# A change to a kernel

A Trainium2 kernel in Tile. Each change is traced through the code before it is run; then its result is given, and at the end why.

## The inputs

From the reference program:

~~~python
D_MODEL = 1024
BATCH = 1
SEQ = 1024
DEPTH = 2
DEC_BATCH = 8
DEC_SEQ = 1
PAST_LEN = 4096
PAGE_SIZE = 128
N_META = 16
N_A_LAYERS = DEPTH // 2
N_B_LAYERS = DEPTH - N_A_LAYERS
NORM_EPS = 1e-6
GDN_HEADS = 8
GDN_DK = 128
GDN_DV = 128
GDN_CONV = 4
GDN_CHUNK = 64
GDN_KEY = GDN_HEADS * GDN_DK
GDN_VAL = GDN_HEADS * GDN_DV
GDN_QKV = 2 * GDN_KEY + GDN_VAL
GDN_IN = GDN_QKV + GDN_VAL + 2 * GDN_HEADS
MLA_HEADS = 8
MLA_Q_LORA = 384
MLA_KV_LORA = 256
MLA_NOPE = 128
MLA_ROPE = 64
MLA_V = 128
MLA_SCALE = 1.0 / math.sqrt(MLA_NOPE + MLA_ROPE)
ROPE_THETA = 10000.0
Q_BLOCK = 128
D_FF = 2816
FFN_CONV = 3
kernel_name = 'yoco_gdn_mla_convffn_step'
~~~

The reference program's inputs, by name, type and shape:

~~~text
x_prompt: float32 [1, 1024, 1024]
x_sample: float32 [8, 1, 1024]
state_delta_S: float32 [1, 8, 8, 128, 128]
state_delta_conv: float32 [1, 8, 3, 3072]
state_ffn_conv: float32 [2, 8, 2, 5632]
cache_kv_latent: float32 [320, 128, 256]
cache_k_rope: float32 [320, 128, 64]
page_table: int32 [8, 32]
meta_tokens: float32 [16, 1024]
a_norm_pre: float32 [1, 1024]
a_norm_post: float32 [1, 1024]
a_w_in: float32 [1, 1024, 4112]
a_conv_w: float32 [1, 4, 3072]
a_log: float32 [1, 8]
a_dt_bias: float32 [1, 8]
a_out_norm: float32 [1, 128]
a_w_out: float32 [1, 1024, 1024]
kv_norm: float32 [1024]
kv_w_a: float32 [1024, 320]
kv_a_norm: float32 [256]
kv_w_uk: float32 [256, 8, 128]
kv_w_uv: float32 [256, 8, 128]
b_norm_pre: float32 [1, 1024]
b_norm_post: float32 [1, 1024]
b_w_q_a: float32 [1, 1024, 384]
b_q_a_norm: float32 [1, 384]
b_w_q_b: float32 [1, 384, 1536]
b_w_out: float32 [1, 1024, 1024]
f_norm_pre: float32 [2, 1024]
f_norm_post: float32 [2, 1024]
f_w_up: float32 [2, 1024, 5632]
f_conv_w: float32 [2, 3, 5632]
f_conv_b: float32 [2, 5632]
f_w_down: float32 [2, 2816, 1024]
~~~

## The kernel

This version passes the check below. Parts that the changes do not touch are left out, as marked.

~~~python
import heapq
import math
from contextlib import ExitStack
import numpy as np
import concourse.bass as bass
import concourse.tile as tile
from concourse import mybir
from concourse._compat import with_exitstack
F32 = mybir.dt.float32
F32R = mybir.dt.float32r
I32 = mybir.dt.int32
AF = mybir.ActivationFunctionType
ALU = mybir.AluOpType
AX = mybir.AxisListType
PSUM = bass.MemoryType.PSUM
DRAM = bass.MemoryType.DRAM
P = 128
D = 1024
KT = D // P
NS = 8
NM = 16
SEQ = 1024
NP = NM + SEQ
T = NS + NP
CH = [(0, 280), (280, 384), (664, 384)]
ORD = (1, 2, 0)
BLK = [(0, 24)] + [(24 + 128 * i, 128) for i in range(8)]
EPS = 1e-6
H = 8
QKV = 3072
C = 116
NCK = 9
PADT = C * NCK
FF = 2816
NFT = FF // P
KVL = 256
ROPE = 64
QL = 384
PAST = 4096
PAGE = 128
CA = 0.4
CA0 = 0.65
CL = 1.25
RL = 0.65
TA = 1.1
TB = 2.0
TX = 1.0
TY = 1.7
LAG = 2
HA = 0.9
HB = 0.01
PTB = 4
SCALE = 1.0 / math.sqrt(192.0)
DKS = 128 ** -0.5
@with_exitstack
def tile_step(ctx: ExitStack, tc: tile.TileContext, I, O, stop=None):
    nc = tc.nc
    V, A, G, PE, SP = nc.vector, nc.scalar, nc.gpsimd, nc.tensor, nc.sync
    def bc(ap, shape):
        while len(ap.shape) < len(shape):
            ap = ap.unsqueeze(len(ap.shape))
        return ap.to_broadcast(shape)
    cp = ctx.enter_context(tc.tile_pool(name="const", bufs=1))
    xs_ = {}
# ... lines 65 to 75 stand in the diff
        xp = es.enter_context(tc.tile_pool(name="acc", bufs=1, side="right", reuse_waits="tile"))
        xs_["acc"] = es
        return [xp.tile([P, KT, n], F32, name=f"acc{c}") for c, (_, n) in enumerate(CH)]
    dp = ctx.enter_context(tc.tile_pool(name="scratch", bufs=1, space=DRAM))
    wg = ctx.enter_context(tc.tile_pool(name="w", bufs=2, side="right"))
    ug = ctx.enter_context(tc.tile_pool(name="u", bufs=3, side="right"))
    mg = ctx.enter_context(tc.tile_pool(name="mm", bufs=2, space=PSUM))
    def utile(nm):
        return ug.tile([P, 388], F32, tag="u", name=nm)
    def mtile(nm):
        return mg.tile([P, 512], F32, tag="mm", name=nm)
    epst = cp.tile([P, 1], F32, name="epst")
    G.memset(epst, EPS)
    def rsqrt(dst, src, scale, n=P):
        A.activation(dst, src, AF.Ln, bias=epst[:n], scale=scale)
        A.activation(dst, dst, AF.Exp, scale=-0.5)
    ident = cp.tile([P, P], F32, name="ident")
    SP.dma_start(ident, I["c_ident"])
    ones = cp.tile([P, P], F32, name="ones")
    G.memset(ones, 1.0)
    xh, xl = open_x("xa", ORD)
    x_d = dp.tile([P, KT, T], F32, name="x_d")
    RS = cp.tile([P, T], F32, name="RS")
    vec = cp.tile([P, 80], F32, name="vec")
    vcol = {}
    fcv = cp.tile([P, 2, 4, 2 * NFT], F32, name="fcv")
    acv = cp.tile([P, 96], F32, name="acv")
    def load_tokens(xt, bi):
        if bi == 0:
            SP.dma_start(xt[0:NS, :], I["x_sample"].rearrange("b o d -> (b o) d"))
            SP.dma_start(xt[NS:NS + NM, :], I["meta_tokens"])
        else:
            SP.dma_start(xt, I["x_prompt"][0, 128 * (bi - 1):128 * bi, :])
    def act_set():
        tc.keep_in_program_order(A.preload_act_table_set("natural_log_exp_and_others"))
    def silu(*ts):
        for t in ts:
            A.activation(t, t, AF.Silu)
        act_set()
    def vc(nm, k=0):
        return vec[:, vcol[nm] + k:vcol[nm] + k + 1]
    def wsplit(pool, st, kt, m, fold, tag, out=None):
        if fold is not None:
            fo = vec[:, vcol[fold]:vcol[fold] + kt]
            G.tensor_tensor(st, st, bc(fo, [P, kt, m]), op=ALU.mult)
        if out is None:
            hi = pool.tile([P, KT * P], F32R, tag=tag + "h", name="wh")
            lo = pool.tile([P, KT * P], F32R, tag=tag + "l", name="wl")
        else:
            hi, lo = out(), out()
        hi, lo = (t[:, :kt * m].rearrange("p (k m) -> p k m", k=kt) for t in (hi, lo))
        A.copy(hi, st)
        V.tensor_tensor(lo, st, hi, op=ALU.subtract)
        return hi, lo
    def wprep(pool, src, kt, m, fold=None, tag="w", out=None):
        st = pool.tile([P, KT * P], F32, tag=tag + "s", name="ws", bufs=1)[:, :kt * m].rearrange("p (k m) -> p k m", k=kt)
# ... lines 132 to 139 left out
    def prep(n):
        if n < len(tiles) and n not in prepped:
            h, ti = tiles[n]
            col = 1024 * ti + P * h
            prepped[n] = wprep(wg, I["a_w_in"][0, :, col:col + P].rearrange("(k p) m -> p k m", p=P), KT, P, fold="a_pre")
    A.preload_act_table_set("natural_log_exp_and_others")
    with tc.tile_pool(name="init", bufs=2, reuse_waits="tile") as ip, \
            tc.tile_pool(name="initps", bufs=2, space=PSUM, reuse_waits="tile") as ipp:
        rows = ip.tile([P, P], F32, name="rows", bufs=1)
        arow = ip.tile([96, P], F32, name="arow", bufs=1)
        def params(spec, conv):
            r0 = r = 8 if len(vcol) else 0
            for nm, ap, k in spec:
                A.dma_start(rows[r:r + k, :], ap.rearrange("(k p) -> k p", p=P))
                vcol[nm] = r
# ... lines 155 to 158 left out
            PE.transpose(pt[:, 0, :r], rows[:r, :], ident[:r, :r])
            V.tensor_copy(vec[:, r0:r], pt[:, 0, r0:r])
            if conv:
                PE.transpose(pt[:, 1, :96], arow, ident[:96, :96])
                V.tensor_copy(acv, pt[:, 1, :96])
        for bi, (t0, n) in enumerate(BLK):
            xt = ip.tile([P, D], F32, name="xt", bufs=4)
            load_tokens(xt, bi)
            if bi == 1:
                params([("a_pre", I["a_norm_pre"][0], 8)], False)
                prep(0)
            elif bi == 2:
                prep(1)
            elif bi == 8:
# ... lines 173 to 179 left out
            sqt = ip.tile([P, D], F32, name="sqt", bufs=1)
            ss = ip.tile([P, 1], F32, name="ss")
            A.activation(sqt[:n], xt[:n], AF.Square, accum_out=ss[:n])
            rsqrt(ss[:n], ss[:n], 1.0 / D, n)
            V.tensor_scalar(xt[:n], xt[:n], ss[:n], None, op0=ALU.mult)
            c = [i for i, (a, m) in enumerate(CH) if a <= t0 < a + m][0]
            o = t0 - CH[c][0]
            for hf in range(2):
                px = ipp.tile([P, 4, P], F32, name="px", bufs=4)
                for k in range(4):
                    PE.transpose(px[:, k, :n], xt[:n, (4 * hf + k) * P:(4 * hf + k + 1) * P], ident[:n, :n])
                (V.tensor_copy if hf and bi % 2 else A.copy)(xh[c][:, 4 * hf:4 * hf + 4, o:o + n], px[:, :, :n])
                V.tensor_tensor(xl[c][:, 4 * hf:4 * hf + 4, o:o + n], px[:, :, :n],
                                xh[c][:, 4 * hf:4 * hf + 4, o:o + n], op=ALU.subtract)
    def mm3(ps, wh, wl, ah, al, start, stop):
        PE.matmul(ps, wh, ah, start=start, stop=False)
        PE.matmul(ps, wh, al, start=False, stop=False)
        PE.matmul(ps, wl, ah, start=False, stop=stop)
    def proj(ps, wh, wl, c):
        for k in range(KT):
            mm3(ps, wh[:, k, :], wl[:, k, :], xh[c][:, k, :], xl[c][:, k, :], k == 0, k == KT - 1)
    def stat(pp, aps, n, dst, dim):
        sm = utile("st_sum")
        for k, a in enumerate(aps):
            sq = utile("st_sq") if k else sm
            A.activation(sq[:, :n], a, AF.Square)
            if k:
                V.tensor_tensor(sm[:, :n], sm[:, :n], sq[:, :n], op=ALU.add)
        ps = pp("st_ps")
        PE.matmul(ps[:, :n], ones, sm[:, :n], start=True, stop=True)
        rsqrt(dst, ps[:, :n], 1.0 / dim)
    def boundary(pp, wide, c, wname, split=True, store=False, defer=False):
        t0, n = CH[c]
        a_ = acc[c]
        def pair(t):
            return t[:, :2 * n].rearrange("p (a b) -> p a b", a=2)
        def add_sq(sm, k):
            sq = wide("sq") if k else sm
            A.activation(pair(sq), a_[:, k:k + 2, :], AF.Square)
            if k:
                V.tensor_tensor(sm[:, :2 * n], sm[:, :2 * n], sq[:, :2 * n], op=ALU.add)
        def finish(sm, out, ahead):
            ps = pp("st_ps")
            with tc.high_priority(ahead):
                for j in range(2):
                    i = PE.matmul(ps[:, :n], ones, sm[:, j * n:j * n + n], start=(j == 0), stop=(j == 1))
                    if not ahead:
                        tc.keep_in_program_order(i)
            rsqrt(out, ps[:, :n], 1.0 / D)
        def residual(k):
            ts = wide("xr")
            ts = [(pair(ts[0]), slice(k, k + 2))] if len(ts) == 1 else [(t[:, :n], k + j) for j, t in enumerate(ts)]
            for t, ks in ts:
                SP.dma_start(t, x_d[:, ks, t0:t0 + n])
# ... lines 234 to 236 left out
        for k in range(0, KT, 2):
            add_sq(sm, k)
        finish(sm, r[:, :n], 2000)
        for k in range(0, KT, 2):
            res = residual(k)
            V.tensor_tensor(a_[:, k:k + 2, :], a_[:, k:k + 2, :], r[:, :n].unsqueeze(1).to_broadcast([P, 2, n]), op=ALU.mult)
            for j in range(2):
                V.scalar_tensor_tensor(a_[:, k + j, :], a_[:, k + j, :], vc(wname, k + j), res[j],
                                       op0=ALU.mult, op1=ALU.add)
# ... lines 246 to 248 left out
        for k in range(0, KT, 2):
            A.copy(xh[c][:, k:k + 2, :], a_[:, k:k + 2, :])
            add_sq(sm, k)
            G.tensor_tensor(xl[c][:, k:k + 2, :], a_[:, k:k + 2, :], xh[c][:, k:k + 2, :], op=ALU.subtract)
            if store:
                SP.dma_start(x_d[:, k:k + 2, t0:t0 + n], a_[:, k:k + 2, :])
# ... lines 255 to 257 left out
    def outp(w, src_d, groups, pool, p0, p1, first=False, skip=0, ob=4):
        def span(c):
            t0, n = CH[c]
            return (t0, n, 0) if c else (t0 + skip, n - skip, skip)
        def prep(g):
            return [wprep(wg, w[P * h:P * h + P, :].rearrange("p (k m) -> p k m", m=P), KT, P, out=out) for h, out in g]
# ... lines 264 to 266 left out
        for gi, g in enumerate(groups):
            ws = nxt or prep(g)
            dq = (p1 - p0) * len(g) / tot
            for ci, c in enumerate(ORD):
                t0, n, s = span(c)
                yield q0 + dq * ci / 3.0
                hl = []
                for h, _ in g:
                    t = utile("of")
                    SP.dma_start(t[:, :n], src_d[h][:, t0:t0 + n])
                    oh, ol = (pool.tile([P, 384], F32R, tag="og" + x, name="og" + x, bufs=ob)[:, :n] for x in "hl")
                    A.copy(oh, t[:, :n])
                    V.tensor_tensor(ol, t[:, :n], oh, op=ALU.subtract)
                    hl.append((oh, ol))
                for m in range(KT):
                    yield q0 + dq * (8 * ci + m) / 24.0
                    ps = mtile("psop")
                    for i in range(len(g)):
                        mm3(ps[:, :n], ws[i][0][:, m, :], ws[i][1][:, m, :], hl[i][0], hl[i][1], i == 0, i == len(g) - 1)
                    a = acc[c][:, m, s:]
                    if first and gi == 0:
                        A.copy(a, ps[:, :n])
                    else:
                        V.tensor_tensor(a, a, ps[:, :n], op=ALU.add)
# ... lines 291 to 293 left out
    def dump(nm):
        with tc.tile_pool(name="dump", bufs=1) as pool:
            for c, (t0, n) in enumerate(CH):
                tt = pool.tile([P, KT, 384], F32, name="dumpt")
                V.tensor_tensor(tt[:, :, :n], xh[c], xl[c], op=ALU.add)
                SP.dma_start(O[nm][:, :, t0:t0 + n], tt[:, :, :n])
# ... lines 300 to 307 left out
    es = ExitStack()
    gp = es.enter_context(tc.tile_pool(name="gconst", bufs=1, reuse_waits="tile"))
    psA = es.enter_context(tc.tile_pool(name="gps", bufs=3, space=PSUM, reuse_waits="tile"))
    psS = es.enter_context(tc.tile_pool(name="gsq", bufs=2, space=PSUM, reuse_waits="tile"))
    psB = es.enter_context(tc.tile_pool(name="gso", bufs=1, space=PSUM, reuse_waits="tile"))
# ... lines 313 to 330 left out
    zp = es.enter_context(tc.tile_pool(name="gz", bufs=1, reuse_waits="tile"))
    hp = es.enter_context(tc.tile_pool(name="ghead", bufs=1, reuse_waits="tile"))
    rp = es.enter_context(tc.tile_pool(name="ggrp", bufs=2, reuse_waits="tile"))
    for g in range(6):
        srow = hp.tile([24, 512], F32, tag="Kh", name="srow", bufs=2)
        SP.dma_start(srow, I["state_delta_conv"][0, :, :, 512 * g:512 * g + 512].rearrange("s r c -> (s r) c"))
        ps = psA.tile([P, 512], F32, tag="g", name="psst")
        for j in range(4):
            PE.transpose(ps[:, 24 * j:24 * j + 24], srow[:, P * j:P * j + P], ident[:24, :24])
        V.tensor_copy(stT[:, 4 * g:4 * g + 4, :], ps[:, :96].rearrange("p (a b) -> p a b", b=24))
    SP.dma_start(O["s_delta_conv"][0, :, 0:2, :], I["state_delta_conv"][0, :, 1:3, :])
    def gates():
# ... lines 343 to 360 left out
        wh, wl = wprep(wg, I["a_w_in"][0, :, 4096:4112].rearrange("(k p) m -> p k m", p=P), KT, 16, fold="a_pre",
                       out=lambda: hp.tile([P, KT * 16], F32R, tag="E", name="wab", bufs=2))
        for c, (t0, n) in enumerate(CH):
            yield 0.25 + 0.15 * c
            ps = psA.tile([P, 512], F32, tag="g", name="psab")
            proj(ps[:16, :n], wh, wl, c)
            A.copy(abT[:, t0:t0 + n], ps[:16, :n])
        def softplus_g(g, x, tmp):
# ... lines 369 to 371 left out
            V.tensor_scalar(tmp, tmp, 1.0, None, op0=ALU.add)
            A.activation(tmp, tmp, AF.Ln)
            V.scalar_tensor_tensor(g, x, 0.0, tmp, op0=ALU.max, op1=ALU.add)
        yield 0.6
        gt = gtile(1)
        ps = psA.tile([P, NCK, 16], F32, tag="g", name="psabt")
        for k in range(NCK):
            PE.transpose(ps[:C, k, :], abT[:, NS + C * k:NS + C * k + C], ident[:16, :16])
        ps8 = psA.tile([P, 16], F32, tag="g", name="psab8")
        PE.transpose(ps8[:NS, :], abT[:, 0:NS], ident[:16, :16])
        xa = gtile(2)
        tmp = gtile(3)
        V.tensor_tensor(xa, ps[:C, :, 0:8], dtb[:C].unsqueeze(1).to_broadcast([C, NCK, H]), op=ALU.add)
        softplus_g(gt, xa, tmp)
        V.tensor_tensor(gt, gt, nea[:C].unsqueeze(1).to_broadcast([C, NCK, H]), op=ALU.mult)
        V.tensor_tensor(gt, gt, gmask, op=ALU.mult)
        x8 = part(304, NS, H)
        t8 = part(312, NS, H)
        V.tensor_tensor(x8, ps8[:NS, 0:8], dtb[:NS], op=ALU.add)
# ... lines 391 to 400 left out
        PE.matmul(ps1[:C], ones[:C, :C], gt, start=True, stop=True)
# ... lines 402 to 404 left out
        for t, x in ((bt, ps[:C, :, 8:16]), (be8, ps8[:NS, 8:16])):
            A.activation(t, x, AF.Exp, scale=-1.0)
            V.tensor_scalar(t, t, 1.0, None, op0=ALU.add)
            V.reciprocal(t, t)
        V.tensor_scalar(nbt, bt, -1.0, None, op0=ALU.mult)
        ps = psA.tile([P, C], F32, tag="g", name="psgct")
        PE.transpose(ps[:NCK * H, :], gc.rearrange("c k h -> c (k h)"), ident[:C, :C])
# ... lines 412 to 414 left out
    def late_params():
        for l in range(2):
            for j in range(4):
# ... lines 418 to 422 left out
                PE.transpose(pt, frow, ident[:2 * NFT, :2 * NFT])
                V.tensor_copy(fcv[:, l, j, :], pt)
    live = {}
    def inproj(n0, n1, p0, p1):
# ... lines 427 to 429 left out
        for i, (n, c) in enumerate(units):
# ... lines 431 to 433 left out
            t0, m = CH[c]
# ... lines 435 to 448 left out
            wh, wl, y, last = live[n]
            ps = mtile("psu")
            proj(ps[:, :m], wh, wl, c)
            if c == 0:
                prep(n + 1)
            if ti == 3:
                A.copy(y[:, t0:t0 + m], ps[:, :m])
# ... lines 456 to 460 left out
            if c == 0:
# ... lines 462 to 465 left out
                A.copy(u[:, 35:35 + m - NS], ps[:, NS:m])
                G.tensor_copy(cs[:, ti, 0:8], us[:, :, 3])
                L, o = 32 + m - NS, 0
            else:
                G.tensor_copy(u[:, 0:3], last)
                A.copy(u[:, 3:3 + m], ps[:, :m])
                L, o = m, 24 + t0
            last = u[:, L:L + 3]
            live[n] = wh, wl, y, last
            if c == 2:
                G.tensor_copy(cs[:, ti, 8:11], last)
            A.activation(y[:, o:o + L], u[:, 0:L], AF.Copy, scale=acv[:, tl:tl + 1])
            for j in range(1, 4):
                V.scalar_tensor_tensor(y[:, o:o + L], u[:, j:j + L], acv[:, 24 * j + tl:24 * j + tl + 1], y[:, o:o + L],
                                       op0=ALU.mult, op1=ALU.add)
# ... lines 481 to 485 left out
    def sum_sq(dst, ps, g):
        sq = rp.tile([C, P], F32, tag="sq", name="sq")
        for i in range(3):
            A.activation(sq, ps[:C, i, :], AF.Square, accum_out=dst[:, 3 * g + i:3 * g + i + 1])
    def chunks(h, p0, p1):
# ... lines 491 to 496 left out
        U = hp.tile([C, NCK, C], F32, tag="U", name="U", bufs=2)
# ... lines 498 to 536 left out
        for b, (b0, b1) in enumerate(BB):
            SP.dma_start(u4[b, :b1 - b0, :, :b1 - b0], U[b0:b1, :, b0:b1])
# ... lines 539 to 545 left out
        for g in range(3):
# ... lines 547 to 549 left out
            for i in range(3):
                PE.transpose(ps[:C, i, :], ck(qt, 3 * g + i), ident)
# ... lines 552 to 560 left out
        rsqrt(frq, ssq, 1.0, C)
        V.tensor_scalar(frq, frq, DKS, None, op0=ALU.mult)
        V.tensor_tensor(frq2, frq, frq, op=ALU.mult)
        yield pos(0.45)
        ps = psA.tile([P, 3, P], F32, tag="g", name="pscs")
        for ti in range(3):
            PE.transpose(ps[:11, ti, :], hd["cs"][:, ti, :], ident)
        csT = rp.tile([11, 3, P], F32, tag="qkv8", name="csT")
        A.copy(csT, ps[:11])
        SP.dma_start(O["s_delta_conv"][0, :, 2, :].rearrange("s (t c) -> s t c", t=3)[:, :, P * h:P * h + P], csT[0:8])
        SP.dma_start(O["p_delta_conv"][0, 0].rearrange("s (t c) -> s t c", t=3)[:, :, P * h:P * h + P], csT[8:11])
        ps = psA.tile([P, 3, P], F32, tag="g", name="psq8")
        for i, t in enumerate((qt, kt, vt)):
            PE.transpose(ps[:NS, i, :], t[:, 0:29:4], ident)
        qkv8 = hd["qkv8"] = rp.tile([NS, 3, P], F32, tag="qkv8", name="qkv8")
        A.copy(qkv8, ps[:NS])
# ... lines 577 to 588 left out
        for b, (b0, b1) in enumerate(BB):
            SP.dma_start(X[b0:b1, :, b0:b1], x4[b, :b1 - b0, :, :b1 - b0])
# ... lines 591 to 596 left out
        for g in range(3):
# ... lines 598 to 604 left out
            A.copy(R[g][32:64, :, 0:32], psr[g][32:64, :, 0:32])
            A.copy(R[g][96:C, :, 0:32], psr[g][96:C, :, 0:32])
# ... lines 607 to 619 left out
        for g in range(3):
            ps = psA.tile([P, 3, P], F32, tag="g", name="psv")
            for i in range(3):
                PE.transpose(ps[:C, i, :], ck(vt, 3 * g + i), ident)
            A.copy(Vt[:, 3 * g:3 * g + 3, :], ps[:C])
        for g in range(3):
# ... lines 626 to 630 left out
            A.copy(R[g][64:C], psr[g][64:C])
# ... lines 632 to 640 left out
        for g in range(3):
# ... lines 642 to 653 left out
            A.copy(wT[:, gs, :], ps)
    def recur(h, p0, p1):
# ... lines 656 to 663 left out
        for g in range(3):
            gs = slice(3 * g, 3 * g + 3)
            pso = psB.tile([P, 3, P], F32, tag="o", name="pso")
            for i in range(3):
# ... lines 668 to 671 left out
                else:
# ... lines 673 to 676 left out
                    V.scalar_tensor_tensor(vn, p1_[:C, :], nbt[:, k, h:h + 1], uB[:, k, :], op0=ALU.mult, op1=ALU.add)
# ... lines 678 to 681 left out
                if S is None:
                    A.copy(Sn, p2)
                else:
                    V.scalar_tensor_tensor(Sn, S, egl[:, k:k + 1], p2, op0=ALU.mult, op1=ALU.add)
# ... lines 686 to 688 left out
            for i in range(3):
                A.activation(sq, pso[:C, i, :], AF.Square, accum_out=f[:, i:i + 1])
            V.tensor_tensor(f, f, frq2[:, gs], op=ALU.mult)
            rsqrt(f, f, 1.0 / P, C)
# ... lines 693 to 696 left out
            for i in range(3):
                PE.transpose(ps[:, C * i:C * i + C], on[:, i, :], ident[:C, :C])
# ... lines 699 to 701 left out
            V.scalar_tensor_tensor(og[:, :n], ps[:, :n], vc("a_out"), hd["z"][:, o0:o0 + n], op0=ALU.mult, op1=ALU.mult)
            SP.dma_start(og_d[h][:, o0:o0 + n], og[:, :n])
        SP.dma_start(O["p_delta_S"][0, 0, h], S)
# ... lines 705 to 707 left out
        for i in range(2):
            A.activation(sq[:, i, :], qkv8[:, i, :], AF.Square, accum_out=s2[:, i:i + 1])
        rsqrt(s2, s2, 1.0, NS)
# ... lines 711 to 713 left out
        ps = psB.tile([P, 2, NS], F32, tag="o", name="ps8t")
        for i in range(2):
            PE.transpose(ps[:, i, :], qkv8[:, i, :], ident[:NS, :NS])
# ... lines 717 to 723 left out
        V.scalar_tensor_tensor(vn, p8[0:NS, :], neg8[:, h:h + 1], qkv8[:, 2, :], op0=ALU.mult, op1=ALU.add)
# ... lines 725 to 730 left out
        A.activation(o8, p8[32:32 + NS, :], AF.Copy)
# ... lines 732 to 734 left out
        V.tensor_reduce(qk, sq[:, 0, :], axis=AX.X, op=ALU.add)
        V.scalar_tensor_tensor(o8, vn, qk, o8, op0=ALU.mult, op1=ALU.add)
        A.activation(sq[:, 0, :], o8, AF.Square, accum_out=qk)
        rsqrt(qk, qk, 1.0 / P, NS)
        V.tensor_scalar(o8, o8, qk, None, op0=ALU.mult)
        yield pos(0.85)
        ps = psB.tile([P, NS], F32, tag="o", name="pso8")
        PE.transpose(ps, o8, ident[:NS, :NS])
        og8 = rp.tile([P, NS], F32, tag="og8", name="og8")
        V.scalar_tensor_tensor(og8, ps, vc("a_out"), hd["z"][:, 0:NS], op0=ALU.mult, op1=ALU.mult)
        SP.dma_start(og_d[h][:, 0:NS], og8)
        for s in range(NS):
# ... lines 747 to 749 left out
            V.scalar_tensor_tensor(Ss[:, s, :], Ss[:, s, :], egB[:, s, h:h + 1], vr[:, s, :], op0=ALU.mult, op1=ALU.add)
        SP.dma_start(O["s_delta_S"][0, :, h].rearrange("s k v -> k s v"), Ss)
    def merge(*streams):
        q = []
        for i, g in enumerate(streams):
# ... lines 755 to 762 left out
    def tail_a(p0, p1):
        nonlocal acc, ogp
        yield p0
        xs_["es"].close()
        acc = open_acc()
        ogp = esr.enter_context(tc.tile_pool(name="ogt", bufs=4, side="right", reuse_waits="tile"))
        yield from outp(w, og_d, (((0, None), (1, None)), ((2, wxt), (3, wxt))), ogp, p0, p1, True)
    def wxt():
        return ogp.tile([P, D], F32R, tag="wx", name="wx", bufs=4)
# ... lines 772 to 774 left out
    def tail_b(p0, p1):
        for bi, (t0, n) in enumerate(BLK):
            yield p0 + (p1 - p0) * bi / 9
            xt = hp.tile([P, D], F32, tag="U", name="xt", bufs=2)
            load_tokens(xt, bi)
            for k0 in range(0, KT, 3):
                q = min(3, KT - k0)
                px = psA.tile([P, 3, P], F32, tag="g", name="pxr")
                for k in range(q):
                    PE.transpose(px[:, k, :n], xt[:n, (k0 + k) * P:(k0 + k + 1) * P], ident[:n, :n])
                xo = rp.tile([P, 3, P], F32, tag="KG", name="xo")
                A.copy(xo[:, :q, :n], px[:, :q, :n])
                SP.dma_start(x_d[:, k0:k0 + q, t0:t0 + n], xo[:, :q, :n])
    acc = ogp = None
# ... lines 789 to 798 left out
    if stop == "og":
        esr.close()
        xs_["acc"].close()
        es.close()
        for h in range(H):
            SP.dma_start(O["dbg"][h], og_d[h])
# ... lines 805 to 807 left out
    es.close()
    xh, xl = open_x("xf")
    def boundaries(wname):
        with ExitStack() as es:
            bp = es.enter_context(tc.tile_pool(name="bnd", bufs=1, reuse_waits="tile"))
            xp = es.enter_context(tc.tile_pool(name="bxr", bufs=2, reuse_waits="tile"))
            stp = es.enter_context(tc.tile_pool(name="bst", bufs=2, space=PSUM, reuse_waits="tile"))
            def wide(nm):
                if nm == "xr":
                    return [xp.tile([P, 768], F32, tag=nm, name=nm)]
                return bp.tile([P, 768], F32, tag=nm, name=nm, bufs=1 if nm[1].isdigit() else 2)
            for c in ORD:
                boundary(lambda nm: stp.tile([P, 512], F32, tag="st", name=nm), wide, c, wname, store=True)
    boundaries("a_post")
    if stop == "xa":
        dump("dbg")
        xs_["es"].close()
        xs_["acc"].close()
        return
    def ffn(l, last):
        GR = 2
        NG = NFT // GR
        with ExitStack() as es:
            def pool(nm, bufs, **kw):
                return es.enter_context(tc.tile_pool(name=nm, bufs=bufs, reuse_waits="tile", **kw))
# ... lines 833 to 836 left out
            sp = pool("fs", 2)
            dnp = pool("fdn", 4, space=PSUM)
            stp = pool("fst", 2, space=PSUM)
            LW = 24 + NP
            stT = fp.tile([P, 2 * NFT, 16], F32, name="fstT")
            for g in range(0, 2 * NFT, 8):
# ... lines 843 to 845 left out
                ps = stp.tile([P, 512], F32, tag="tr", name="fpst")
                for j in range(q):
                    PE.transpose(ps[:, 16 * j:16 * j + 16], srow[:, P * j:P * j + P], ident[:16, :16])
                V.tensor_copy(stT[:, g:g + q, :], ps[:, :16 * q].rearrange("p (a b) -> p a b", b=16))
            SP.dma_start(O["s_ffn_conv"][l, :, 0, :], I["state_ffn_conv"][l, :, 1, :])
            def up_begin(tl):
                wh, wl = wprep(wg, I["f_w_up"][l, :, P * tl:P * tl + P].rearrange("(k p) m -> p k m", p=P), KT, P,
# ... lines 853 to 857 left out
                return wh, wl, u, us
            def up_mm(st, c, first=False):
                wh, wl, u, us = st
                t0, n = CH[c]
                ps = mtile("fps")
                proj(ps[:, :n], wh, wl, c)
                if first and c:
                    a = u[:, 18 + t0:18 + t0 + n]
                    A.copy(a, ps[:, :n])
# ... lines 867 to 873 left out
            def up_end(st, tl, cs, slot):
                wh, wl, u, us = st
# ... lines 876 to 878 left out
                A.activation(y, u[:, 0:LW], AF.Identity, scale=fcv[:, l, 0, tl:tl + 1], bias=fcv[:, l, 3, tl:tl + 1])
                for j in range(1, 3):
                    V.scalar_tensor_tensor(y, u[:, j:j + LW], fcv[:, l, j, tl:tl + 1], y, op0=ALU.mult, op1=ALU.add)
                return y
            def up_pair(i, cs, j, first=False):
                if first:
                    sg, sv = up_begin(i), up_begin(NFT + i)
                    for c in ORD[:2]:
                        for st in (sg, sv):
                            up_mm(st, c, True)
                    for st in (sg, sv):
                        up_mm(st, ORD[2])
# ... lines 891 to 900 left out
                    for c in range(3):
                        up_mm(sv, c)
                yv = up_end(sv, NFT + i, cs, GR + j)
                V.tensor_tensor(yg, yg, yv, op=ALU.mult)
                gh = gp.tile([P, T], F32R, tag="gh", name="gh")
                gl = gp.tile([P, T], F32R, tag="gl", name="gl")
                ysm = yg[:, 0:22:3]
                A.copy(gh[:, 0:NS], ysm)
                A.copy(gh[:, NS:], yg[:, 24:])
                sub = V if i == NFT - 1 else G
                sub.tensor_tensor(gl[:, 0:NS], ysm, gh[:, 0:NS], op=ALU.subtract)
                sub.tensor_tensor(gl[:, NS:], yg[:, 24:], gh[:, NS:], op=ALU.subtract)
                return gh, gl
            def rows_out(g, cs):
                ps = stp.tile([P, 2 * GR, P], F32, tag="tr", name="frow")
                for j in range(2 * GR):
                    PE.transpose(ps[:10, j, :], cs[:, j, :], ident)
                ro = sp.tile([10, 2, GR * P], F32, tag="ro", name="fro", bufs=1)
                A.copy(ro, ps[:10].rearrange("p (a b) c -> p a (b c)", a=2))
                col = GR * P * g
                SP.dma_start(O["s_ffn_conv"][l, :, 1, :].rearrange("s (a c) -> s a c", a=2)[:, :, col:col + GR * P], ro[0:8])
                SP.dma_start(O["p_ffn_conv"][l, 0].rearrange("s (a c) -> s a c", a=2)[:, :, col:col + GR * P], ro[8:10])
            def down_weights(i, end):
                st = dwp.tile([P, D], F32, tag="ds", name="ds", bufs=1)
                SP.dma_start(st, I["f_w_down"][l, P * i:P * i + P, :])
                if end:
                    o = D * (i % GR)
                    dh, dl = (x[0].rearrange("p k n -> p (k n)")[:, o:o + D] for x in (xh, xl))
                else:
                    dh = dwp.tile([P, D], F32R, tag="dh", name="dh")
                    dl = dwp.tile([P, D], F32R, tag="dl", name="dl")
                A.copy(dh, st)
                V.tensor_tensor(dl, st, dh, op=ALU.subtract)
                return dh, dl
            def down(first, parts, order):
                for c, m in order:
                    t0, n = CH[c]
                    ps = dnp.tile([P, 384], F32, tag="dn", name="fdn")
                    for j, ((gh, gl), (dh, dl)) in enumerate(parts):
                        mm3(ps[:, :n], dh[:, P * m:P * m + P], dl[:, P * m:P * m + P], gh[:, t0:t0 + n], gl[:, t0:t0 + n],
                            j == 0, j == len(parts) - 1)
                    if first:
                        A.copy(acc[c][:, m, :], ps[:, :n])
                        continue
                    with tc.high_priority(300):
                        V.tensor_tensor(acc[c][:, m, :], acc[c][:, m, :], ps[:, :n], op=ALU.add)
            nxr = [0]
            def wide_f(nm):
                if nm == "xr":
                    nxr[0] += 1
                    if nxr[0] % 2:
                        return [dwp.tile([P, D], F32, tag="ds", name=nm, bufs=1)]
                    return [utile(nm), utile(nm)]
# ... lines 954 to 959 stand in the diff
                parts = [up_pair(GR * g + j, cs, j, g + j == 0) for j in range(GR)]
                rows_out(g, cs)
                end = g == NG - 1
                if prev and not end:
                    down(g == 1, prev, [(c, m) for c in ORD for m in range(KT)])
                    prev = []
# ... lines 966 to 971 stand in the diff
                late.append(boundary(lambda nm: stp.tile([P, 512], F32, tag="tr", name=nm), wide_f, c, f"f_post{l}", not last, not last,
                                     True))
                if last:
                    t0, n = CH[c]
                    for bi, (b0, bn) in enumerate(BLK):
                        if not t0 <= b0 < t0 + n:
                            continue
                        yt = wg.tile([P, D], F32, tag="wl" if bi % 2 else "wh", name="yt")
                        for hf in range(2):
                            ps = stp.tile([P, 512], F32, tag="tr", name="fyt")
                            for k in range(4):
                                PE.transpose(ps[:bn, P * k:P * k + P], acc[c][:, 4 * hf + k, b0 - t0:b0 - t0 + bn], ident)
                            A.copy(yt[:bn, 512 * hf:512 * hf + 512], ps[:bn])
                        if bi == 0:
                            SP.dma_start(O["y_sample"].rearrange("b o d -> (b o) d"), yt[0:NS, :D])
                        else:
                            SP.dma_start(O["y_prompt"][0, 128 * (bi - 1):128 * bi, :], yt[:, :D])
            for f in late:
                if f:
                    f()
    ffn(0, False)
    if stop == "xf":
        dump("dbg")
        xs_["es"].close()
        xs_["acc"].close()
        return
    es = ExitStack()
    ukr = es.enter_context(tc.tile_pool(name="mlas", bufs=1, reuse_waits="tile"))
    ql = ukr.tile([P, 2, NS, 32], F32, name="ql")
    qr_s = ukr.tile([P, NS, 32], F32, name="qr_s")
    G.memset(ql, 0.0)
    G.memset(qr_s, 0.0)
    cTs = ukr.tile([P, 2, NS], F32, name="cTs")
    krTs = ukr.tile([P, NS], F32, name="krTs")
    c_new = ukr.tile([NS, KVL], F32, name="c_new")
    pgt = ukr.tile([P, NS], I32, name="pgt")
    for r in range(4):
        SP.dma_start(pgt[32 * r:32 * r + 32, :], I["page_table"].rearrange("b j -> j b"))
    rq = ukr.tile([P, 6], F32, name="rq")
    SP.dma_start(rq, I["c_rq"])
    idx = ukr.tile([P, 4, NS], I32, name="idx")
    idr = ukr.tile([P, 2, NS], I32, name="idr")
    for g in range(4):
        V.tensor_scalar(idx[:, g, :], pgt, 16.0, rq[:, g:g + 1], op0=ALU.mult, op1=ALU.add)
    for g in range(2):
        V.tensor_scalar(idr[:, g, :], pgt, 8.0, rq[:, 4 + g:5 + g], op0=ALU.mult, op1=ALU.add)
    emp = ExitStack()
    mp = emp.enter_context(tc.tile_pool(name="mla", bufs=1, reuse_waits="tile"))
    cTh = mp.tile([P, 2, T], F32R, name="cTh")
    cTl = mp.tile([P, 2, T], F32R, name="cTl")
    qah = mp.tile([P, 3, T], F32R, name="qah")
    qal = mp.tile([P, 3, T], F32R, name="qal")
    RQ = mp.tile([P, T], F32, name="RQ")
    cosq = mp.tile([P, T], F32, name="cosq")
# ... lines 1026 to 1030 left out
    def rope(u, t0, n, tmp=utile):
# ... lines 1032 to 1036 left out
        V.tensor_tensor(u, u, sw[:, :n], op=ALU.add)
    with ExitStack() as e2:
        trp = e2.enter_context(tc.tile_pool(name="kvtr", bufs=3, space=PSUM, reuse_waits="tile"))
        stp = e2.enter_context(tc.tile_pool(name="kvst", bufs=2, space=PSUM, reuse_waits="tile"))
        def kst(nm):
            return stp.tile([P, 512], F32, tag="st", name=nm)
        wkv = I["kv_w_a"].rearrange("(k p) m -> p k m", p=P)
        def lat_begin(j):
            if j == 2:
                st = wg.tile([P, KT * P], F32, tag="ws", name="ws", bufs=1).rearrange("p (k m) -> p k m", k=KT)
                for d_ in range(2):
                    SP.dma_start(st[:, :, 64 * d_:64 * d_ + 64], wkv[:, :, KVL:])
                return wsplit(wg, st, KT, P, "kv", "w")
            src = wkv[:, :, P * j:P * j + P] if j < 2 else \
                I["b_w_q_a"][0].rearrange("(k p) m -> p k m", p=P)[:, :, P * (j - 3):P * (j - 3) + P]
            return wprep(wg, src, KT, P, fold="kv" if j < 2 else "b_pre")
        def lat_mm(w, j, c):
            t0, n = CH[c]
            ps = mtile("latps")
            proj(ps[:, :n], w[0], w[1], c)
            a = acc[c][:, j, :]
            if j < 2:
                A.copy(a, ps[:, :n])
# ... lines 1060 to 1062 left out
        def lat_kv(c):
            t0, n = CH[c]
            r = utile("rkv")
            stat(kst, [acc[c][:, m, :] for m in range(2)], n, r[:, :n], KVL)
            for m in range(2):
                a = acc[c][:, m, :]
                V.scalar_tensor_tensor(a, a, vc("kv_a", m), r[:, :n], op0=ALU.mult, op1=ALU.mult)
            A.copy(cTh[:, :, t0:t0 + n], acc[c][:, 0:2, :])
            G.tensor_tensor(cTl[:, :, t0:t0 + n], acc[c][:, 0:2, :], cTh[:, :, t0:t0 + n], op=ALU.subtract)
            if c == 0:
                V.tensor_copy(cTs, acc[0][:, 0:2, 0:NS])
        def lat_kr(c):
            t0, n = CH[c]
            a = acc[c][:, 2, :]
            rope(a, t0, n)
            A.copy(kTh[:, t0:t0 + n], a)
            V.tensor_tensor(kTl[:, t0:t0 + n], a, kTh[:, t0:t0 + n], op=ALU.subtract)
            if c == 0:
                V.tensor_copy(krTs, acc[0][:, 2, 0:NS])
        def lat_qa(c):
            t0, n = CH[c]
            stat(kst, [acc[c][:, 3 + m, :] for m in range(3)], n, RQ[:, t0:t0 + n], QL)
            for m in range(3):
                a = acc[c][:, 3 + m, :]
                A.activation(qah[:, m, t0:t0 + n], a, AF.Copy, scale=vc("b_qa", m))
                V.scalar_tensor_tensor(qal[:, m, t0:t0 + n], a, vc("b_qa", m), qah[:, m, t0:t0 + n], op0=ALU.mult, op1=ALU.subtract)
        w0, w1 = lat_begin(0), lat_begin(1)
        for c in ORD[:2]:
            lat_mm(w0, 0, c)
            lat_mm(w1, 1, c)
        lat_mm(w0, 0, ORD[2])
        lat_mm(w1, 1, ORD[2])
        for j in range(2, 6):
            w = lat_begin(j)
            for c in ORD:
# ... lines 1098 to 1104 left out
        for bi, (t0, n) in enumerate(BLK):
            c = [i for i, (a, m) in enumerate(CH) if a <= t0 < a + m][0]
            o = t0 - CH[c][0]
            pt = trp.tile([P, 3 * P], F32, tag="tr", name="kvt")
            for k in range(3):
                PE.transpose(pt[:n, P * k:P * k + P], acc[c][:, k, o:o + n], ident)
            tk = utile("tk")
            A.copy(tk[:n, :KVL + ROPE], pt[:n, :KVL + ROPE])
            if bi == 0:
                V.tensor_copy(c_new, tk[0:NS, :KVL])
                SP.dma_start(O["s_kv_latent"].rearrange("b o r -> (b o) r"), tk[0:NS, :KVL])
                SP.dma_start(O["s_k_rope"].rearrange("b o r -> (b o) r"), tk[0:NS, KVL:KVL + ROPE])
            a = NS if bi == 0 else 0
            SP.dma_start(O["p_kv_latent"][0, t0 + a - NS:t0 + n - NS, :], tk[a:n, :KVL])
            SP.dma_start(O["p_k_rope"][0, t0 + a - NS:t0 + n - NS, :], tk[a:n, KVL:KVL + ROPE])
    xs_["es"].close()
    xs_["acc"].close()
    with ExitStack() as e2:
        ap = e2.enter_context(tc.tile_pool(name="at", bufs=2, reuse_waits="tile"))
        sp = e2.enter_context(tc.tile_pool(name="ats", bufs=3, reuse_waits="tile"))
# ... lines 1125 to 1128 left out
        def atile(nm):
            return sp.tile([P, 384], F32, tag=nm, name=nm, bufs=3 if nm == "qu" else 2)
# ... lines 1131 to 1134 left out
        def heads_in(h, p0, p1):
# ... lines 1136 to 1138 left out
            def weights():
                st = wg.tile([P, KT * P], F32, tag="ws", name="ws", bufs=1).rearrange("p (k m) -> p k m", k=KT)
# ... lines 1141 to 1147 left out
                hd["w"] = wsplit(wg, st[:, :nk, :], nk, P, None, "w")
                pt = mtile("ukt")
                for k in range(2):
                    PE.transpose(pt[:, P * k:P * k + P], st[:, 3 + k, :], ident)
                hd["ukT"] = sp.tile([P, 256], F32, tag="ukT", name="ukT", bufs=2)
                A.copy(hd["ukT"], pt[:, :256])
# ... lines 1154 to 1160 left out
            def q_mm(k0, c):
                t0, n = CH[c]
                wh, wl = hd["w"]
                ps = mtile("qps")
                for k in range(3):
                    mm3(ps[:, :n], wh[:, k0 + k, :], wl[:, k0 + k, :], qah[:, k, t0:t0 + n], qal[:, k, t0:t0 + n], k == 0, k == 2)
# ... lines 1167 to 1169 left out
            def q_nope(c):
                u, t0, n = q_mm(0, c)
                A.copy(hd["qnh"][:, t0:t0 + n], u)
                G.tensor_tensor(hd["qnl"][:, t0:t0 + n], u, hd["qnh"][:, t0:t0 + n], op=ALU.subtract)
                if c == 0:
                    pq = mtile("pq")
# ... lines 1176 to 1178 left out
            def q_rope(c):
                u, t0, n = q_mm(5, c)
                rope(u, t0, n, atile)
                for j in range(2):
                    qr = at[h + j]["qr"]
                    a, b = slice(64 * j, 64 * j + 64), slice(64 - 64 * j, 128 - 64 * j)
                    A.copy(qr[a, t0:t0 + n], u[a])
# ... lines 1186 to 1189 left out
            def keys(c):
                t0, n = CH[c]
                wh, wl = hd["w"]
                ps = mtile("knps")
                for k in range(2):
                    mm3(ps[:, :n], wh[:, 3 + k, :], wl[:, 3 + k, :], cTh[:, k, t0:t0 + n], cTl[:, k, t0:t0 + n], k == 0, k == 1)
                A.copy(hd["knh"][:, t0:t0 + n], ps[:, :n])
                V.tensor_tensor(hd["knl"][:, t0:t0 + n], ps[:, :n], hd["knh"][:, t0:t0 + n], op=ALU.subtract)
            def v_weights():
                uh, ul = wprep(wg, wuv[:, :, 256 * (h // 2):256 * (h // 2) + 256], 2, 256)
# ... lines 1200 to 1202 left out
            def vals(kb):
# ... lines 1204 to 1206 left out
                ps = mtile("vps")
# ... lines 1208 to 1211 left out
                A.copy(hd["vt"][:n, kb, :], ps[:n, :256])
# ... lines 1213 to 1218 left out
            tot, acc = sum(u[0] for u in units), 0.0
            for cost, f in units:
                yield p0 + (p1 - p0) * acc / tot
                f()
                acc += cost
        def attend():
            ot = {}
            def scores(h, i):
# ... lines 1227 to 1234 left out
                if step * npc < nk:
                    a = step * npc
                    pcs.append((a, nk - a, mtile("scx")[:nq, :nk - a]))
                for a, n, ps in pcs:
# ... lines 1239 to 1243 left out
                    if d0 < a + n:
                        m0 = d0 - C * i
                        V.tensor_tensor(ps[:, d0 - a:n], ps[:, d0 - a:n], cmask[:nq, m0:m0 + n - (d0 - a)], op=ALU.add)
                mx = sp.tile([C, 2], F32, tag="mx", name="mx")
                ls = sp.tile([C, 2], F32, tag="ls", name="ls")
# ... lines 1249 to 1254 left out
                pp = sp.tile([C, NP], F32, tag="P", name="P")
                A.activation(pp[:nq, :step * npc].rearrange("p (a b) -> p a b", a=npc), main, AF.Exp, bias=mx[:nq, 0:1], scale=SCALE,
                             accum_out=ls[:nq, 0:1])
                if len(pcs) > npc:
                    a, n, ps = pcs[-1]
                    A.activation(pp[:nq, a:a + n], ps, AF.Exp, bias=mx[:nq, 0:1], scale=SCALE, accum_out=ls[:nq, 1:2])
                    V.tensor_tensor(ls[:nq, 0:1], ls[:nq, 0:1], ls[:nq, 1:2], op=ALU.add)
# ... lines 1262 to 1264 left out
            def mix(h, i, k4, st):
# ... lines 1266 to 1268 left out
                pt = mtile("ptr")[:, :4 * C].rearrange("p (a b) -> p a b", a=4)
                pT = sp.tile([C, 4, C], F32, tag="pT", name="pT", bufs=PTB)
                for j, kb in enumerate(kbs):
                    kk = min(C, nk - C * kb)
                    PE.transpose(pt[:kk, j, :nq], pp[:nq, C * kb:C * kb + kk], ident[:nq, :nq])
                kk = min(C, nk - C * kbs[-1])
                nf = len(kbs) if kk == C else len(kbs) - 1
                if nf:
                    A.copy(pT[:, :nf, :nq], pt[:C, :nf, :nq])
                if nf < len(kbs):
                    A.copy(pT[:kk, nf, :nq], pt[:kk, nf, :nq])
                def product():
# ... lines 1281 to 1283 left out
                    for j, kb in enumerate(kbs):
# ... lines 1285 to 1298 left out
            prev = None
            for g in range(H * NCK + 1):
# ... lines 1301 to 1304 left out
                if prev is not None:
                    h, i = divmod(g - 1, NCK)
                    for k4 in range(0, i + 1, 4):
                        yield a + b * (0.5 + 0.5 * k4 / (i + 1))
                        queue.append(mix(h, i, k4, prev))
                        if len(queue) > LAG:
                            queue.pop(0)()
                prev = cur
# ... lines 1313 to 1316 left out
    acc = open_acc()
    with ExitStack() as e2:
        dc = e2.enter_context(tc.tile_pool(name="dc", bufs=1, reuse_waits="tile"))
        krp = e2.enter_context(tc.tile_pool(name="dkr", bufs=2, reuse_waits="tile"))
        cpg = e2.enter_context(tc.tile_pool(name="dcp", bufs=4, reuse_waits="tile"))
        ogp = e2.enter_context(tc.tile_pool(name="ogt", bufs=8, reuse_waits="tile"))
        sp = e2.enter_context(tc.tile_pool(name="ds", bufs=2, reuse_waits="tile"))
# ... lines 1324 to 1331 left out
        def dtr(nm):
            return trp.tile([P, 512], F32, tag="tr", name=nm)
        def cache_unit(b, gp):
# ... lines 1335 to 1342 left out
            for gg in range(2):
                pt = dtr("dkt")
                for i in range(4):
                    PE.transpose(pt[:, P * i:P * i + P], krt[:, P * (4 * gg + i):P * (4 * gg + i) + P], ident)
                V.tensor_copy(krT[:, gg, :], pt)
            cT = []
            for k in range(2):
                yield
                t = sp.tile([P, 4, 512], F32, tag="cT", name="cT")
                cT.append(t)
                for gg in range(2):
                    for hf in range(2):
                        pt = dtr("dct_")
                        for i in range(4):
                            o = (2 * i + hf) * KVL + P * k
                            PE.transpose(pt[:, P * i:P * i + P], cg[gg][:, o:o + P], ident)
                        if hf:
                            V.tensor_copy(t[:, 2 * gg + hf, :], pt)
                        else:
                            A.copy(t[:, 2 * gg + hf, :], pt)
            yield
            sc = scp.tile([P, 512], F32, tag="sc", name="dscr")
            for k in (0, 2, 1):
                for j in range(4):
# ... lines 1367 to 1369 left out
                    else:
                        hf = 64 * (j % 2)
                        PE.matmul(o, qr_s[hf:hf + 64, b, :], krT[hf:hf + 64, j // 2, :], start=False, stop=False,
                                  tile_position=(hf, 32 * j))
            yield
            mx = MX[:, b:b + 1] if gp == 0 else sp.tile([P, 1], F32, tag="mx", name="dmx")
            ls = LS[:, b:b + 1] if gp == 0 else sp.tile([P, 1], F32, tag="ls", name="dls")
            V.tensor_reduce(mx, sc, axis=AX.X, op=ALU.max)
            nb = sp.tile([P, 1], F32, tag="nb", name="nb")
            V.tensor_scalar(nb, mx, -SCALE, None, op0=ALU.mult)
            p = sp.tile([P, 512], F32, tag="p", name="p")
            A.activation(p, sc, AF.Exp, bias=nb, scale=SCALE, accum_out=ls)
            pT = sp.tile([P, 4, P], F32, tag="dpT", name="dpT")
            pt = dtr("dpt")
            for i in range(4):
                PE.transpose(pt[:, P * i:P * i + P], p[:, P * i:P * i + P], ident)
            A.copy(pT, pt.rearrange("p (a b) -> p a b", a=4))
# ... lines 1387 to 1395 left out
            w2 = sp.tile([P, 2], F32, tag="w2", name="w2")
            nm = sp.tile([P, 1], F32, tag="nm", name="nm")
            V.tensor_tensor(nm, MX[:, b:b + 1], mx, op=ALU.max)
# ... lines 1399 to 1410 left out
        def join(p0, p1):
# ... lines 1412 to 1476 left out
            yt = dc.tile([P, KVL], F32, name="ys")
# ... lines 1478 to 1538 left out
def kernel(**inputs):
# ... lines 1540 to 1544 left out
    I, O, feed = {}, {}, {}
    for n, a in arrays.items():
        feed[f"in_{n}_dram"] = a
        I[n] = nc.dram_tensor(f"in_{n}_dram", a.shape, mybir.dt.from_np(a.dtype), kind="ExternalInput").ap()
    for n, shape in _OUTS:
        O[n] = nc.dram_tensor(f"out_{n}_dram", shape, F32, kind="ExternalOutput").ap()
# ... lines 1551 to 1554 left out
~~~

## The check

Each version is built for the chip and then run in the instruction-level simulator with its race detector on. The run must end, and the outputs must be finite and agree with the reference within bounds. A version can fail by a data race, a semaphore race, a deadlock, NaN or inf, wrong values, a read of memory that it has not written, or a refusal by the build. The simulator fills memory that was never written with NaN and refuses most reads of bytes that still belong to an earlier tile. Tile gives a tile its slot at its first write; tiles of one tag take their slots in the order in which the code first writes them, while other ready work may be reordered; a deadlock over slots is found when the kernel is built.

## Change 1, to the kernel above

~~~diff
--- before.py
+++ after.py
@@ -65,11 +65,11 @@
     def open_x(nm, order=(0, 2, 1)):
         es = ExitStack()
         xp = es.enter_context(tc.tile_pool(name=nm, bufs=1, side="right", reuse_waits="tile"))
-        xs_["es"] = es
+        xs_["es"], xs_["pool"] = es, xp
         hl = {}
         for c in order:
             for x in "hl":
-                hl[x, c] = xp.tile([P, KT, CH[c][1]], F32R, name=f"{nm}{x}{c}")
+                hl[x, c] = xp.tile([P, KT, CH[c][1]], F32R, tag=f"{nm}{x}{c}", name=f"{nm}{x}{c}")
         return [hl["h", c] for c in range(3)], [hl["l", c] for c in range(3)]
     def open_acc():
         es = ExitStack()
@@ -954,6 +954,45 @@
                 if nm == "s1" and not late:
                     return dwp.tile([P, 768], F32, tag="s1", name=nm, bufs=1)
                 return fup.tile([P, LW], F32, tag="u", name=nm) if nm == "sq" else fup.tile([P, LW], F32, tag="y" + nm[1], name=nm, bufs=1)
+            def last_chunk(prev, c):
+                t0, n = CH[c]
+                blks = [(bi, b0 - t0, bn) for bi, (b0, bn) in enumerate(BLK) if t0 <= b0 < t0 + n]
+                xt, yts = [], []
+                xc = xs_["pool"].tile([P, KT, 384], F32, tag="xbh1", name="xc")
+                SP.dma_start(xc[:, :, :n], x_d[:, :, t0:t0 + n])
+                xrow = xs_["pool"].tile([P, 3, D], F32, tag="xbl1", name="xrow")
+                for i, (bi, o, bn) in enumerate(blks):
+                    for hf in range(2):
+                        ps = stp.tile([P, 512], F32, tag="tr", name="fxt")
+                        for k in range(4):
+                            PE.transpose(ps[:bn, P * k:P * k + P], xc[:, 4 * hf + k, o:o + bn], ident)
+                        A.copy(xrow[:bn, i, 512 * hf:512 * hf + 512], ps[:bn])
+                aw = xs_["pool"].tile([P, KT, 384], F32, tag="xbh2", name="aw")
+                sqs = xs_["pool"].tile([P, KT, 384], F32, tag="xbl2", name="sqs")
+                a_ = acc[c]
+                for m in range(KT):
+                    down(False, prev, [(c, m)])
+                    A.activation(sqs[:, m, :n], a_[:, m, :], AF.Square)
+                    A.activation(aw[:, m, :n], a_[:, m, :], AF.Copy, scale=vc(f"f_post{l}", m))
+                    if m:
+                        V.tensor_tensor(sqs[:, 0, :n], sqs[:, 0, :n], sqs[:, m, :n], op=ALU.add)
+                rc = sp.tile([P, 4], F32, tag="rc", name="rc", bufs=1)
+                ps = mtile("st_c")
+                for i, (bi, o, bn) in enumerate(blks):
+                    PE.matmul(ps[:bn, i:i + 1], sqs[:, 0, o:o + bn], ones[:, 0:1], start=True, stop=True)
+                rsqrt(rc[:, 0:3], ps[:, 0:3], 1.0 / D)
+                for i, (bi, o, bn) in enumerate(blks):
+                    yt = wg.tile([P, D], F32, tag="wl" if i % 2 else "wh", name="yt")
+                    for hf in range(2):
+                        ps = dnp.tile([P, 512], F32, tag="dn", name="fyt")
+                        for k in range(4):
+                            PE.transpose(ps[:bn, P * k:P * k + P], aw[:, 4 * hf + k, o:o + bn], ident)
+                        V.scalar_tensor_tensor(yt[:bn, 512 * hf:512 * hf + 512], ps[:bn], rc[:bn, i:i + 1],
+                                               xrow[:bn, i, 512 * hf:512 * hf + 512], op0=ALU.mult, op1=ALU.add)
+                        if bi == 0:
+                            SP.dma_start(O["y_sample"].rearrange("b o d -> (b o) d")[:, 512 * hf:512 * hf + 512], yt[0:NS, 512 * hf:512 * hf + 512])
+                        else:
+                            SP.dma_start(O["y_prompt"][0, 128 * (bi - 1):128 * bi, 512 * hf:512 * hf + 512], yt[:, 512 * hf:512 * hf + 512])
             prev, late = [], []
             for g in range(NG):
                 cs = sp.tile([P, 2 * GR, 10], F32, tag="cs", name="fcs")
@@ -966,6 +1005,9 @@
                 dw = [down_weights(GR * g + j, end) for j in range(GR)]
                 prev = prev + list(zip(parts, dw))
             for c in ORD:
+                if last and c == ORD[2]:
+                    last_chunk(prev, c)
+                    break
                 down(False, prev, [(c, m) for m in range(KT)])
                 if len(late) == 2 and not last:
                     late.pop(0)()
~~~

### Trace

1. The diff hunk by hunk.
 - Hunk 1 (`open_x`): `xs_["pool"] = xp` is stored, and each x tile gets the explicit tag `f"{nm}{x}{c}"`. Shapes and dtype are unchanged.
 - Hunk 2 (`last_chunk`): it takes `xc`, `xrow`, `aw` and `sqs` (F32, 3072 elements each) in tags `xbh1`, `xbl1`, `xbh2`, `xbl2`; `rc` [128,4] in a new tag of `sp`; PSUM tiles in `tr`, `mm` and `dn`; and `yt` in `wh`/`wl`. It reads `x_d` and writes `y_sample` and `y_prompt`.
 - Hunk 3: in the `for c in ORD` loop, when `last` and `c == ORD[2]`, `last_chunk(prev, c)` replaces the down, boundary and output path, then `break`.

2. Which chunk and blocks? `ORD = (1, 2, 0)`, so `ORD[2]` is 0, with `t0, n = 0, 280`. The blocks with `t0 <= b0 < 280` are (0,24), (24,128) and (152,128); the next starts at 280. So `blks = [(0,0,24),(1,24,128),(2,152,128)]`. The last ends at column 280, which is exactly `n`. Three entries fit `xrow[P, 3, D]`, and columns 0 to 2 of `rc` fit in 4.

3. Tag sizes. `xbh1` belongs to chunk 1: KT*384 = 3072 elements of 4 bytes. `xc` is 8*384 = 3072 and `xrow` is 3*1024 = 3072; `aw` and `sqs` are the same in the chunk 2 tags. No growth, provided the pool live at this call was opened as "xb". That `open_x` call is in lines left out, so nothing is rested on it.

4. Are the old tiles in those slots still needed? The final group's down weights go to `x[0]` of `xh` and `xl`, which are the chunk 0 tags. Chunks 1 and 2 are read last by `proj` in the last `up_pair`, which the code issues before `last_chunk`. With `bufs=1`, the first write of each new tile waits for the old tile's release, and that release depends only on the old tile's earlier accesses. No cycle arises, because none of those accesses needs `xc`, `xrow`, `aw` or `sqs`.

5. `SP.dma_start(xc[:, :, :n], x_d[:, :, t0:t0 + n])`: `x_d` is a tile, so an earlier boundary's stores are ordered before it. In this ffn the boundary's store argument is `not last`, which is False, so no later store touches it.

6. Row transposes: `xc[:, 4*hf+k, o:o+bn]` is [128, bn], and the output is `ps[:bn, P*k:P*k+P]`. The evacuation `A.copy(xrow[:bn, i, ...], ps[:bn])` reads only `bn` partitions over 4*128 = 512 written columns. For block 0 that is 24 rows. All read bytes are written.

7. The m loop. At m = 0, `down(False, prev, [(0, 0)])` accumulates into `acc[0][:, 0, :]`; ScalarE then squares it into `sqs[:, 0, :280]` and scales it into `aw`. At m = 4 and m = 7 the same happens and VectorE adds `sqs[:, m, :n]` into `sqs[:, 0, :n]`. Each plane is written before its read. Does the raised priority on the add let the square run early? No: the read of `acc` is a tracked dependency. A scale given as a [128,1] pointer with Copy is a legal ACTIVATE operand.

8. The statistic. `ps = mtile("st_c")` is a [128,512] tile in a recycled `mm` bank. The matmuls write:
 - i = 0: `ps[:24, 0:1]`, from a stationary operand of 24 columns.
 - i = 1: `ps[:128, 1:2]`.
 - i = 2: `ps[:128, 2:3]`.
 Each contracts 128 partitions with `ones[:, 0:1]`, so the sums of squares land one token per partition, as intended. Each is a lone start/stop matmul, so a later `start` clearing the bank's bits does not harm earlier data: the Trainium skill's PSUM page says `first_mm` clears bits, not data.

9. Is everything read afterwards also written? The next line is `rsqrt(rc[:, 0:3], ps[:, 0:3], 1.0 / D)`. With the default `n=P` this reads 128 partitions by columns 0, 1 and 2. Columns 1 and 2 are full. Column 0 was written on partitions 0 to 23 only, so partitions 24 to 127 of column 0, 104 words, were not written by any instruction on this tile.

10. Could something fill those words? A matmul with a 24-partition output writes 24 partitions; that PSUM page says the inactive partitions of the written quadrant keep their data. No memset of `ps` is printed in the function. The bank served earlier `mm` tiles such as `fps` from `proj`, so the words hold an earlier tile's bytes. On silicon the stale values would reach only `rc[24:128, 0]`, which nobody uses, since `rc[:bn, i:i+1]` takes 24 rows for i = 0. The check, however, refuses the read itself, and the Ln activation performs it unconditionally, on every schedule.

11. Does the surrounding code read partial PSUM tiles in full? The printed evacuations keep to what was written: `ps[:bn]` for `fyt`, `pt[:n, ...]` for `kvt`, and the split `pT[:kk, nf, :nq]` for a short last key block. Nothing printed closes step 9.

12. Remaining places. `fyt` at [P,512] in `dn` is 2 KiB, one bank, the same as the padded 384-wide tile, so PSUM stays at 4 + 2 + 2 = 8 banks. `scalar_tensor_tensor` takes one PSUM tensor (`ps`), an SBUF scalar `rc[:bn, i:i+1]` and SBUF `xrow`, all starting at partition 0. `yt` [P, 1024] fits `wh`/`wl`. The block 0 output uses `yt[0:NS]`, 8 of 24 written rows. For the other blocks all 128 rows are written, one half per DMA.

13. After `break`, `for f in late: if f: f()` sees what chunks 1 and 2 appended; the returned values are in left-out lines. The skipped boundary's work on chunk 0 is replaced by squares, rsqrt, the `f_post` scale and the residual: y = acc·w·r + x, which agrees with the old formula.

14. Weighing. Slot reuse of the x tags looked riskiest but is ordered by releases, and the arithmetic is consistent. The one certain fault is the 128-partition read of column 0 of `st_c`, of which only 24 partitions are written. The build has no evident reason to object, so the forecast is that the simulator stops at the Ln activation for reading PSUM bytes that this tile never wrote and that belong to an earlier one.

Verdict before the run: it reads memory that it has not written, or goes out of bounds (chance of passing: 10 in 100).

### Result

The version read memory that it had not written, or went out of bounds.

~~~text
RuntimeError: Attempt to read data for psum tensor st_c_32544 (id: 2295) accessed memory that's potentially conflicting with
  - fps_31895 (line 86, id: 2248)
~~~

## Trying a fix

Step 9 names this fault: `rsqrt(rc[:, 0:3], ps[:, 0:3], 1.0 / D)` reads the tile reported as `st_c_32544` where it was not written. `fps_31895`, allocated at line 86, `mtile`'s return, is the bank's earlier tile. Each read must stop at its block's `bn` partitions.

~~~diff
--- before.py
+++ after.py
@@ -981,5 +981,6 @@
                 for i, (bi, o, bn) in enumerate(blks):
                     PE.matmul(ps[:bn, i:i + 1], sqs[:, 0, o:o + bn], ones[:, 0:1], start=True, stop=True)
-                rsqrt(rc[:, 0:3], ps[:, 0:3], 1.0 / D)
+                for i, (bi, o, bn) in enumerate(blks):
+                    rsqrt(rc[:bn, i:i + 1], ps[:bn, i:i + 1], 1.0 / D, bn)
                 for i, (bi, o, bn) in enumerate(blks):
                     yt = wg.tile([P, D], F32, tag="wl" if i % 2 else "wh", name="yt")
~~~

Each Ln now reads one column over exactly the 24, 128 or 128 partitions that its matmul wrote, and the Exp and the later scalar operand use the same rows of `rc`. The bias is cut to `epst[:bn]`. The patch adds four small activations and no space. The other reads in `last_chunk` stay within written bytes. What remains is a fault that this one hid in the output transposes or in left-out lines, which is unlikely. Chance of passing: 88 in 100.

The patched version passed the check.

The pass confirms that reading each column over its own `bn` partitions removes the unwritten read, and that the check meets no further fault in `last_chunk`; the patched version was not run on a chip. The patch cures the fault and keeps every part of the change. It gives up only the single call over three columns: six activations stand where two did. No other printed line of `last_chunk` needs the same mend.

## Why change 1 failed

The deciding rule is the stated check: most reads of bytes that still belong to an earlier tile are refused, the Ln activation's read among them, whether or not the value is used later. Before the change, chunk 0 went through `boundary`, where `finish` multiplies by the 128-column `ones`; it wrote all 128 partitions of `ps[:, :n]`, so the default `n=P` of `rsqrt` was safe.

On a chip (not run) the stale words would reach only `rc[24:128, 0]`, while `rc[:bn, i:i+1]` takes 24 rows of column 0. Each partition is its own lane, so by the code only the checker objects.

The trace in hindsight. The forecast was right, and by the real cause. Steps 8 to 10 decided it, and they hold: 128 − 24 = 104 words of column 0 are left unwritten. Step 10 even guessed the earlier owner.

The recounts hold too: 24 + 128 + 128 = 280 columns, 8·384 = 3·1024 = 3072 elements, 4 + 2 + 2 = 8 banks.

Step 3 left the pool name "xb" open, and step 13 left the returned boundary values open; both rest on left-out lines. The patched version keeps that code and passes, so for the check the slot reuse of step 4 and the space of the tags are sound, though the pool's name is still not shown.

To carry over. When a change gathers matmul results of differing partition counts into columns of one PSUM tile, recycled or not, compare the partitions written in each column with the partitions the evacuating instruction reads, including a helper's default height such as `n=P`.
